# A change to a kernel

A Trainium2 kernel in raw Bass. Each change is traced through the code before it is run; then its result is given, and at the end why.

## The inputs

From the reference program:

~~~python
D_MODEL = 1024
BATCH = 1
SEQ = 256
DEPTH = 2
CHUNK = 64
PLE_DIM = 256
SSD_HEAD_DIM = 64
SSD_HEADS = D_MODEL // SSD_HEAD_DIM
SSD_INNER = SSD_HEADS * SSD_HEAD_DIM
SSD_GROUPS = 4
SSD_STATE = 128
SSD_CONV = 4
SSD_CONV_DIM = SSD_INNER + 2 * SSD_GROUPS * SSD_STATE
ATTN_HEAD_DIM = 64
ATTN_Q_HEADS = 16
ATTN_KV_HEADS = 4
ATTN_Q_WIDTH = ATTN_Q_HEADS * ATTN_HEAD_DIM
ATTN_KV_WIDTH = ATTN_KV_HEADS * ATTN_HEAD_DIM
ATTN_WINDOW = 128
WINDOW_CHUNKS = ATTN_WINDOW // CHUNK
ROPE_THETA = 10000.0
POOL_WINDOWS = (2, 4, 8, 16)
POOL_GROUPS = len(POOL_WINDOWS)
POOL_WIDTH = 1024
POOL_GROUP_DIM = POOL_WIDTH // POOL_GROUPS
N_BRANCHES = 3
BRANCH_WIDTH = 1024
IN_SIZES = (SSD_INNER, SSD_CONV_DIM, SSD_HEADS, ATTN_Q_WIDTH, ATTN_KV_WIDTH, ATTN_KV_WIDTH, POOL_WIDTH, N_BRANCHES * D_MODEL)
N_IN = SSD_INNER + SSD_CONV_DIM + SSD_HEADS + ATTN_Q_WIDTH + 2 * ATTN_KV_WIDTH + POOL_WIDTH + N_BRANCHES * D_MODEL
MOE_GROUPS = 4
MOE_EXPERTS_PER_GROUP = 4
~~~

The reference program's inputs, by name, type and shape:

~~~text
x: float32 [1, 256, 1024]
p: float32 [2, 1, 256, 256]
positions: int32 [1, 256]
w_in: float32 [2, 1024, 8720]
ssd_conv_w: float32 [2, 4, 2048]
ssd_conv_b: float32 [2, 2048]
ssd_dt_bias: float32 [2, 16]
ssd_a_log: float32 [2, 16]
ssd_d: float32 [2, 16]
ssd_norm_w: float32 [2, 1024]
attn_sinks: float32 [2, 16]
pool_w: float32 [2, 4, 256, 256]
pool_scale: float32 [2, 1024]
w_branch: float32 [2, 3, 1024, 1024]
w_out: float32 [2, 1024, 1024]
ln1_g: float32 [2, 1024]
ln1_b: float32 [2, 1024]
router_group_w: float32 [2, 1024, 4]
router_group_b: float32 [2, 4]
router_expert_w: float32 [2, 1024, 16]
router_expert_b: float32 [2, 16]
exp_w_gate: float32 [2, 4, 4, 1024, 256]
exp_w_up: float32 [2, 4, 4, 1024, 256]
exp_w_down: float32 [2, 4, 4, 256, 1024]
ln2_g: float32 [2, 1024]
ln2_b: float32 [2, 1024]
ple_w_proj: float32 [2, 256, 1024]
ple_w_gate: float32 [2, 1024, 1024]
ln3_g: float32 [2, 1024]
ln3_b: float32 [2, 1024]
~~~

## The kernel

This version passes the check below. Parts that the changes do not touch are left out, as marked.

~~~python
from contextlib import ExitStack
import numpy as np
import concourse.bass as bass
from concourse import mybir
F32 = mybir.dt.float32
F32R = mybir.dt.float32r
I32 = mybir.dt.int32
ALU = mybir.AluOpType
ACT = mybir.ActivationFunctionType
AX = mybir.AxisListType
P = 128
DEPTH, SEQ, D = 2, 256, 1024
TT = SEQ // P
KT = D // P
HALF = 512
PLE = 256
SSD_HEADS, SSD_P, SSD_GROUPS, SSD_N, SSD_CONV = 16, 64, 4, 128, 4
SSD_R = SSD_HEADS // SSD_GROUPS
GW = SSD_R * SSD_P
XBC = D + 2 * SSD_GROUPS * SSD_N
XBC_T = XBC // P
Q_HEADS, KV_HEADS, HD = 16, 4, 64
ROT = HD // 2
CHUNK = 64
POOL_WINDOWS = (2, 4, 8, 16)
MOE_G, MOE_E = 4, 4
NE = MOE_G * MOE_E
HID = 256
ALPHA = (2.0 * DEPTH) ** 0.25
EPS = 1e-5
NEG = -1e30
CAP = 96
COL_Z, COL_XBC = 0, D
COL_DT = COL_XBC + XBC
COL_Q = COL_DT + SSD_HEADS
COL_KV = COL_Q + Q_HEADS * HD
COL_PU = COL_KV + 2 * KV_HEADS * HD
COL_GATE = COL_PU + D
UNITS = (
# ... lines 40 to 48 left out
RING = 3
UNIT_W = 8 * HALF
NU = len(UNITS)
assert NU % RING == 0
UNIT_AT = {u: i for i, u in enumerate(UNITS)}
UNIT_DMAS = 2
SPLIT_KINDS = ("q", "kv", "pu", "xbc", "gate", "branch", "z", "out", "gu", "down", "ple_gate")
PIECES = 4
PIECE_W = UNIT_W // PIECES
HI_RING = 4
SPLIT_UNITS = [u for u in UNITS if u[0] in SPLIT_KINDS]
NPIECE = PIECES * len(SPLIT_UNITS)
assert NPIECE % HI_RING == 0
MOE_UNITS = [u for u in SPLIT_UNITS if u[0] in ("gu", "down")]
PIECE_AT = {u: PIECES * i for i, u in enumerate(SPLIT_UNITS)}
def remainder_on_pool(unit):
    if unit in (("q", 0), ("out", 0), ("ple_gate", 0)):
        return (1, 2, 3)
    return (1, 3) if unit[0] in ("q", "kv", "pu", "xbc") else (3,)
REMAINDER, REMAINDERS, MOE_REMAINDERS = [], {"dve": 0, "pool": 0}, {"dve": 0, "pool": 0}
# ... lines 69 to 74 left out
ROUNDS = [(0, 0), (1, 0), (0, 1), (1, 1)]
SSD_ROUNDS = [(g, c) for g in range(SSD_GROUPS) for c in range(TT)]
SSD_FILL = {1: ("z1", ("z", 1), 1), 3: ("g_att0", ("gate", 2), 0), 5: ("g_att1", ("gate", 3), 1),
# ... lines 78 to 80 left out
    def job(name, bank):
        jobs.append((name, bank))
    def pair(name, n):
        for t in range(TT):
            job((name, t), 2 * (n % 2) + t)
    def transposes(name):
        for t in range(TT):
            for j in range(2):
                job((name, t, j), 4 + 2 * t + j)
# ... lines 90 to 185 left out
JOBS = job_table()
NBANK = 8
JOB_AT, BANK_JOBS = {}, [0] * NBANK
# ... lines 189 to 201 left out
CONST_COLS = {}
_at = 0
for _n, _w in (("ident", P), ("inv", ROT), ("upto", P), ("after", P), ("mask0", P), ("mask1", 192),
               ("band0", 4 * BAND0), ("band1", 4 * P), ("weight4", 4), ("iota", CAP)):
    CONST_COLS[_n] = (_at, _w)
    _at += _w
NCONST = _at
NFIRST = P + ROT
def shape_constants():
# ... lines 211 to 229 left out
    c["weight4"] = np.broadcast_to(np.array([[4, 3, 2, 1]]), (P, 4))
    c["iota"] = np.broadcast_to(np.arange(CAP)[None, :], (P, CAP))
    out = np.zeros((P, NCONST), np.float32)
    for n, (o, w) in CONST_COLS.items():
        out[:, o:o + w] = c[n]
    return out
VEC_ROWS = SSD_CONV * XBC_T + XBC_T + KT + KT
V_CB = SSD_CONV * XBC_T
V_PS = V_CB + XBC_T
V_NW = V_PS + KT
ROWS = {"dt_bias": (0, 16), "a_log": (16, 16), "d": (32, 16), "sinks": (48, 16), "rb": (64, 20)}
RROW = 84
PARAM_INC = 10 * 16
ROUND = float(3 * 2 ** 22)
TWO_PI = (6.28125, 0.0019350051879882812, 3.019915981956753e-07)
PI_F = 3.1415925
COMBINE = 20
DVE_STEPS = 125
ROUNDED = 20 + KT + NE + 2 * MOE_G
def program(nc, x, p, positions, w_in, conv_w, conv_b, dt_bias, a_log, ssd_d, norm_w, sinks, pool_w,
            pool_scale, w_branch, w_out, ln1_g, ln1_b, rg_w, rg_b, re_w, re_b, w_gate, w_up, w_down,
            ln2_g, ln2_b, ple_proj, ple_gate, ln3_g, ln3_b, consts, out):
    with ExitStack() as ctx:
        def sb(name, shape, dt=F32):
            return ctx.enter_context(nc.sbuf_tensor(name, [P] + shape, dt))
        def sb_shared(*tensors):
            handles = []
            for i, (name, shape) in enumerate(tensors):
                last = i == len(tensors) - 1
                with nc.sbuf_tensor(name, [P] + shape, F32) if not last else ExitStack() as handle:
                    handles.append(sb(name, shape) if last else handle)
            return handles
        def sem(name):
            return ctx.enter_context(nc.semaphore(name))
        NS = MOE_G * CAP
# ... lines 265 to 286 left out
        E = p1_segs[:, 0:1024].rearrange("p (a r l) -> p a r l", a=2, r=SSD_R)
# ... lines 288 to 327 left out
        mv = sb("mv", [TT, 2])
        overflow = sb("overflow", [1], I32)
        rstd = sb("rstd", [2, TT])
        rt = sb("rt", [24, TT, 16])
# ... lines 332 to 334 left out
        bank = [ctx.enter_context(nc.psum_tensor(f"bank{i}", [P, HALF], F32)) for i in range(NBANK)]
        def const(name):
            o, w = CONST_COLS[name]
            return cst[:, o:o + w]
        ident, upto, after = const("ident"), const("upto"), const("after")
# ... lines 340 to 393 left out
        group_ready = sem("group_ready")
        flag_ready = sem("flag_ready")
        sel_ready = sem("sel_ready")
        silu_s = sem("silu_s")
        stored = sem("stored")
        passed_wait = sem("passed_wait")
        def full(name, L):
            b, k = JOB_AT[name]
            return bank_full[b], L * BANK_JOBS[b] + (k + 1)
        def free(name, L):
            b, k = JOB_AT[name]
            return bank_free[b], L * BANK_JOBS[b] + (k + 1)
        def taken(name, L):
            b, k = JOB_AT[name]
            return bank_free[b], L * BANK_JOBS[b] + (k + 2)
        def ps(name):
            return bank[JOB_AT[name][0]]
        def reduced(ap):
            return ap.bitcast(F32R)
        def piece(unit, i):
            whole, lo = (x[:, UNIT_AT[unit] % RING, :].rearrange("p (k n) -> p k n", k=KT) for x in (ring, weight_lo))
            hi = weight_hi[:, (PIECE_AT[unit] + i) % HI_RING, :]
            if unit[0] == "xbc":
                cols = slice(i * P, (i + 1) * P)
                return whole[:, :, cols], lo[:, :, cols], hi.rearrange("p (k n) -> p k n", k=KT)
            ks = slice(2 * i, 2 * i + 2)
            return whole[:, ks, :], lo[:, ks, :], hi.rearrange("p (k n) -> p k n", k=2)
        dt_lo = weight_lo[:, UNIT_AT[("dt", 0)] % RING, :].rearrange("p (k n) -> p k n", k=KT)[:, :, 0:SSD_HEADS]
        def split(unit, i, L):
            engine, k = REMAINDER[PIECE_AT[unit] + i]
            return remainder_ready[engine], L * REMAINDERS[engine] + (k + 1)
        def slot(unit):
            return ring[:, UNIT_AT[unit] % RING, :]
# ... lines 427 to 473 left out
        def _(pe):
            mm, tr = nc.tensor.matmul, nc.tensor.transpose
            def done(ins, name):
                ins.then_inc(bank_full[JOB_AT[name][0]], 1)
# ... lines 478 to 483 left out
            with pe.Fori(0, DEPTH) as L:
                def arrived(unit):
                    u = UNIT_AT[unit]
                    pe.wait_ge(unit_full[u % RING], L * (NU // RING * 32) + 32 * (u // RING + 1))
                def transposes(name, t, src, ready):
                    for j in range(2):
                        pe.wait_ge(ready[0], ready[1] + j if ready[0] is h_ready else ready[1])
                        pe.wait_ge(*free((name, t, j), L))
                        for i in range(4):
                            f = (4 * j + i) * P
                            last = tr(ps((name, t, j))[:, i * P:(i + 1) * P], src[:, t, f:f + P], ident)
                        done(last, (name, t, j))
                def product(out_, a, b, first, last, piece_done):
                    (ah, al), (bh, bl) = a, b
                    start = mm(out_, reduced(al), reduced(bh), start=first, stop=False)
                    middle = mm(out_, reduced(ah), reduced(bh), start=False, stop=False)
                    if piece_done:
                        middle.then_inc(piece_free, 1)
                    return start, mm(out_, reduced(ah), reduced(bl), start=False, stop=last)
                def token_piece(name, unit, t, i, lhs):
                    _, lo, hi = piece(unit, i)
                    for kk in range(2):
                        k = 2 * i + kk
                        cols = slice(t * P, (t + 1) * P)
                        start, last = product(
                            ps((name, t))[:, :], (lhs[0][:, k, cols], lhs[1][:, k, cols]), (hi[:, kk, :], lo[:, kk, :]),
                            k == 0, k == KT - 1, piece_done=t == TT - 1 and kk == 1)
                        if k == 0 and t == 0:
                            start.then_inc(unit_free, 1)
                        if k == KT - 1:
                            done(last, (name, t))
                def tokens(name, unit, lhs):
                    for t in range(TT):
                        pe.wait_ge(*free((name, t), L))
                    for i in range(PIECES):
                        pe.wait_ge(*split(unit, i, L))
                        for t in range(TT):
                            token_piece(name, unit, t, i, lhs)
# ... lines 522 to 553 left out
                def qk_transposes(t):
                    pe.wait_ge(qrot_ready, L * TT + (t + 1))
                    rot = G[:, t, :, :].rearrange("p a b -> p (a b)")
                    for n, name in enumerate((("qT", t, 0), ("qT", t, 1), ("kT", t))):
                        pe.wait_ge(*free(name, L))
                        for i in range(4):
                            last = tr(ps(name)[:, i * P:(i + 1) * P],
                                      rot[:, (4 * n + i) * P:(4 * n + i + 1) * P], ident)
                        done(last, name)
# ... lines 563 to 580 left out
                def probs_transposes(r):
                    t, half = ROUNDS[r]
                    pe.wait_ge(probs_ready, L * 4 + (r + 1))
                    for b in range(2 if t == 0 else 4):
                        name = ("PT", r, b)
                        pe.wait_ge(*free(name, L))
                        for i in range(4):
                            src = P0[:, 4 * b + i, :] if t == 0 else \
                                P1[:, 4 * (b // 2) + i, (b % 2) * P:(b % 2 + 1) * P]
                            last = tr(ps(name)[:, i * P:(i + 1) * P], src, ident)
                        done(last, name)
# ... lines 592 to 605 left out
                def h_transposed(name, t, i):
                    transposes(name, t, h, (h_ready, L * 12 + (4 * i + 2 * t + 1)))
# ... lines 608 to 687 left out
                def y(n):
                    g, c = SSD_ROUNDS[n]
                    pe.wait_ge(decay_ready, L * 8 + (n + 1))
                    pe.wait_ge(*free(("y", n), L))
                    for r in range(SSD_R):
                        hd = SSD_R * g + r
                        last = mm(ps(("y", n))[:, r * SSD_P:(r + 1) * SSD_P], E[:, n % 2, r, :],
                                  xdt[:, c, hd * SSD_P:(hd + 1) * SSD_P], start=True, stop=True)
                    if c == 1:
                        last = mm(ps(("y", n))[:, GW:2 * GW], cbm[:, g % 2, 2, :],
                                  xde[:, g * GW:(g + 1) * GW], start=True, stop=True)
                    done(last, ("y", n))
# ... lines 700 to 728 left out
                def merged_transposes(t):
                    transposes("mT", t, G[:, 0, :, :], (merged_ready, L * TT + (t + 1)))
# ... lines 731 to 742 left out
                def projection(t, *halves):
                    for j in halves or range(2):
                        name = ("proj", t, j)
                        pe.wait_ge(*free(name, L))
                        for k in range(2):
                            last = mm(ps(name)[:, :], pT[:, k, t * P:(t + 1) * P],
                                      wp[:, k, j * HALF:(j + 1) * HALF], start=k == 0, stop=k == 1)
                            if t + j + k == 0:
                                last.then_inc(unit_free, 1)
                        done(last, name)
# ... lines 753 to 775 left out
                def gate_up(e):
                    arrived(("gu", e))
                    w = slot(("gu", e)).rearrange("p (k n) -> p k n", k=KT)
                    for i, name in enumerate((("hg", e), ("hu", e))):
# ... lines 780 to 785 left out
                                if i + f + k == 0:
                                    last.then_inc(unit_free, 1)
                        done(last, name)
                def free_acc():
                    for t in range(TT):
                        for j in range(2):
                            pe.wait_ge(*free(("acc", t, j), L))
                pe.wait_ge(flag_ready, L + 1)
                pe.sem_inc(passed_wait, 1)
                with pe.If(pe.value_load(overflow[0:1, 0:1], min_val=0, max_val=1) == 0):
                    pe.wait_ge(sel_ready, L + 1)
                    for d in range(KT):
                        name = ("sorted", d)
                        pe.wait_ge(*free(name, L))
                        for t in range(TT):
                            last = mm(ps(name)[:, 0:NS], h[:, t, d * P:(d + 1) * P], sel[:, t, :],
                                      start=t == 0, stop=t == 1)
                        done(last, name)
                    pe.wait_ge(*taken(("sorted", KT - 1), L))
                    def gate_up_piece(e, i):
                        pe.wait_ge(*split(("gu", e), i, L))
                        _, lo, hi = piece(("gu", e), i)
                        slots = slice(e // MOE_E * CAP, (e // MOE_E + 1) * CAP)
                        for kk in range(2):
                            k = 2 * i + kk
                            start, last = product(ps(("hgu", e))[0:CAP, :], (hS[:, k, slots], hS_lo[:, k, slots]),
                                                  (hi[:, kk, :], lo[:, kk, :]), k == 0, k == KT - 1, kk == 1)
                            if k == 0:
                                start.then_inc(unit_free, 1)
                            if k == KT - 1:
                                done(last, ("hgu", e))
                    def expert_transposes(e):
                        pe.wait_ge(act_ready, L * NE + (e + 1))
                        pe.wait_ge(*free(("uT", e), L))
                        for k in range(2):
                            last = tr(ps(("uT", e))[:, k * CAP:(k + 1) * CAP], u_s[0:CAP, e % 2, k * P:(k + 1) * P],
                                      ident[0:CAP, 0:CAP])
                        done(last, ("uT", e))
                    def down_piece(e, i):
                        g, x, k = e // MOE_E, e % MOE_E, i % 2
                        unit = ("down", e - e % 2)
                        if k == 0:
                            pe.wait_ge(*taken(("uT", e), L))
                        pe.wait_ge(*split(unit, i, L))
                        _, lo, hi = piece(unit, i)
                        for j in range(2):
                            if x + k == 0:
                                pe.wait_ge(*free(("yg", g, j), L))
                            start, last = product(
                                ps(("yg", g, j))[0:CAP, :], (uT_hi[:, e % 2, k, :], uT_lo[:, e % 2, k, :]),
                                (hi[:, j, :], lo[:, j, :]), x + k == 0, x + k == MOE_E, j == 1)
                            if i + j == 0:
                                start.then_inc(unit_free, 1)
                            if x + k == MOE_E:
                                done(last, ("yg", g, j))
                    def slot_weights(g):
                        pe.wait_ge(combine_ready, L + 1)
                        pe.wait_ge(*free(("weight", g), L))
                        for t in range(TT):
                            last = mm(ps(("weight", g))[0:CAP, 0:MOE_E], sel[:, t, g * CAP:(g + 1) * CAP],
                                      rt[:, COMBINE, t, g * MOE_E:(g + 1) * MOE_E], start=t == 0, stop=t == 1)
                        done(last, ("weight", g))
                    def selection_transposes(g):
                        pe.wait_ge(*free(("back", g), L))
                        for t in range(TT):
                            last = tr(ps(("back", g))[0:CAP, t * P:(t + 1) * P],
                                      sel[:, t, g * CAP:(g + 1) * CAP], ident)
                        done(last, ("back", g))
                    for e in range(0, NE, 2):
                        pe.wait_ge(*free(("hgu", e), L))
                        for i in range(PIECES):
                            gate_up_piece(e, i)
                        pe.wait_ge(*free(("hgu", e + 1), L))
                        for i in range(PIECES):
                            gate_up_piece(e + 1, i)
                            if e == 0 and i < 2:
                                slot_weights(2 * i)
                                slot_weights(2 * i + 1)
                            elif e == 0:
                                selection_transposes(2 * i - 4)
                                selection_transposes(2 * i - 3)
                            if i == 2:
                                expert_transposes(e)
                        down_piece(e, 0)
                        expert_transposes(e + 1)
                        down_piece(e, 1)
                        down_piece(e + 1, 2)
                        down_piece(e + 1, 3)
                    free_acc()
                    for g in range(MOE_G):
                        pe.wait_ge(*taken(("yg", g, 1), L))
                        for t in range(TT):
                            for j in range(2):
                                rows_, cols = reduced(selT[0:CAP, g, t * P:(t + 1) * P]), slice(j * HALF, (j + 1) * HALF)
                                mm(ps(("acc", t, j))[:, :], rows_, reduced(yg_lo[g // 2][0:CAP, g % 2, cols]),
                                   start=g == 0, stop=False)
                                last = mm(ps(("acc", t, j))[:, :], rows_, reduced(yg[0:CAP, g, cols]),
                                          start=False, stop=g == MOE_G - 1)
                                if g == MOE_G - 1:
                                    done(last, ("acc", t, j))
                with pe.Else():
                    for e in range(0, NE, 2):
                        gate_up(e)
                        gate_up(e + 1)
                        if e == 0:
                            pe.wait_ge(combine_ready, L + 1)
                            for b in range(NE // 2):
                                pe.wait_ge(*free(("comb", b), L))
                                for i in range(2):
                                    x1 = 2 * b + i
                                    for t in range(TT):
                                        last = mm(ps(("comb", b))[:, i * SEQ + t * P:i * SEQ + (t + 1) * P],
                                                  rt[:, COMBINE, t, x1:x1 + 1].to_broadcast([P, P]), ident,
                                                  start=True, stop=True)
                                done(last, ("comb", b))
                            pe.sem_inc(bank_full[4], NE // 2)
                            pe.sem_inc(bank_full[5], NE // 2)
                            free_acc()
                        arrived(("down", e))
                        for i in range(2):
                            w = slot(("down", e))[:, i * 2048:(i + 1) * 2048].rearrange("p (k n) -> p k n", k=2)
                            pe.wait_ge(act_ready, L * NE + (e + i + 1))
                            for t in range(TT):
                                for j in range(2):
                                    for k in range(2):
                                        last = mm(ps(("acc", t, j))[:, :],
                                                  act_t[:, i, k * SEQ + t * P:k * SEQ + (t + 1) * P],
                                                  w[:, k, j * HALF:(j + 1) * HALF],
                                                  start=e + i + k == 0, stop=e + i + k == NE)
                                        if i + t + j + k == 0:
                                            last.then_inc(unit_free, 1)
                                    if e + i == NE - 1:
                                        done(last, ("acc", t, j))
                    pe.sem_inc(piece_free, PIECES * len(MOE_UNITS))
                tokens_in_turn("pg0", ("ple_gate", 0), h2, ("hT3", lambda t: h_transposed("hT3", t, 2)))
                tokens_in_turn("pg1", ("ple_gate", 1), h2)
        @block.scalar
        def _(act):
            def ev(out_, name, L, func=ACT.Copy, in_=None, last=True, **kw):
                ins = nc.scalar.activation(out_, ps(name)[:, :] if in_ is None else in_, func, **kw)
                if last:
                    ins.then_inc(bank_free[JOB_AT[name][0]], 1)
            act.dma_start(h[:, 1, :], x[0, P:2 * P, :]).then_inc(start_loads[1], 16)
            act.wait_ge(angles_ready, 1)
            nc.scalar.activation(sinT[:], ang[:, 2], ACT.Sin)
            nc.scalar.activation(cosT[:], ang[:, 3], ACT.Sin).then_inc(sines_done, 1)
            act.dma_start(cst[:, NFIRST:NCONST], consts[:, NFIRST:NCONST]).then_inc(const_loaded, 16)
            with act.Fori(0, DEPTH) as L:
                def evict_split(name, dst, t):
                    for j in range(2):
                        act.wait_ge(*full((name, t, j), L))
                        nc.scalar.activation(reduced(dst[:, 4 * j:4 * j + 4, t * P:(t + 1) * P]),
                                             ps((name, t, j)).rearrange("p (a b) -> p a b", a=4),
                                             ACT.Copy).then_inc(rounded, 1)
                def rounding(unit, pieces=range(PIECES)):
                    u = UNIT_AT[unit]
                    act.wait_ge(unit_full[u % RING], L * (NU // RING * 32) + 32 * (u // RING + 1))
                    for i in pieces:
                        whole, _, hi = piece(unit, i)
                        act.wait_ge(piece_free, L * NPIECE + (PIECE_AT[unit] + i + 1))
                        nc.scalar.activation(reduced(hi), whole, ACT.Copy).then_inc(piece_rounded, 1)
                def evict_transposed(name, dst):
                    for t in range(TT):
                        for j in range(2):
                            act.wait_ge(*full((name, t, j), L))
                            ev(dst[:, 4 * j:4 * j + 4, t * P:(t + 1) * P], (name, t, j), L,
                               in_=ps((name, t, j)).rearrange("p (a b) -> p a b", a=4))
                def evict_pair(name, n, dst, func):
                    for t in range(TT):
                        act.wait_ge(*full((name, t), L))
                        ev(dst[:, t, n * HALF:(n + 1) * HALF], (name, t), L, func)
                def xbc(n):
                    for b in range(2):
                        act.wait_ge(*full((f"xbc{n}", b), L))
                        if n >= 2 and b == 0:
                            act.wait_ge(conv_done, L * 4 + (n - 1))
                        ev(xin[:, n % 2, 2 * b:2 * b + 2, 3:3 + SEQ], (f"xbc{n}", b), L,
                           in_=ps((f"xbc{n}", b)).rearrange("p (a b) -> p a b", a=2))
                def silu(n):
                    act.wait_ge(conv_done, L * 4 + (n + 1))
                    v = xconv[:, 4 * n:4 * n + 4, :]
                    nc.scalar.activation(v, v, ACT.Silu).then_inc(silu_done, 1)
                def exp_scores(r):
                    t, _ = ROUNDS[r]
                    act.wait_ge(scores_ready, L * 4 + (r + 1))
                    v = P0[:, :, :] if t == 0 else P1[:, :, CHUNK:SEQ]
                    nc.scalar.activation(amax[:, 3 + (r % 2), :], amax[:, 1 + (r % 2), :], ACT.Exp)
                    nc.scalar.activation(v, v, ACT.Exp).then_inc(exp_done, 1)
                def probs_values(r):
                    t, half = ROUNDS[r]
                    for b in range(2 if t == 0 else 4):
                        act.wait_ge(*full(("PT", r, b), L))
                        o = PTs[:, 0, b] if t == 0 else PTs[:, b // 2, b % 2]
                        ev(o.rearrange("p a b -> p (a b)"), ("PT", r, b), L)
                    for g in range(2):
                        act.wait_ge(*full(("PV", r, g), L))
                        v = ps(("PV", r, g))[0:HD, :].rearrange("p (a b c) -> p a b c", a=2, b=2)
                        f = 4 * half + 2 * g
                        for b in range(2):
                            ev(attT[b * HD:(b + 1) * HD, f:f + 2, t * P:(t + 1) * P], ("PV", r, g), L,
                               in_=v[:, :, b, :], last=b == 1)
                rounding(("q", 0), (0,))
                evict_split("hT1", hT, 0)
                rounding(("q", 0), (1, 2, 3))
                evict_split("hT1", hT, 1)
                rounding(("q", 1))
                rounding(("kv", 0))
                rounding(("pu", 0))
                rounding(("pu", 1))
                evict_pair("pu0", 0, xtok, ACT.Copy)
                rounding(("xbc", 0))
                evict_pair("pu1", 1, xtok, ACT.Copy)
                for t in range(TT):
                    for j in range(2):
                        act.wait_ge(*full(("qT", t, j), L))
                        ev(qT[:, 4 * j:4 * j + 4, t * P:(t + 1) * P], ("qT", t, j), L,
                           in_=ps(("qT", t, j)).rearrange("p (a b) -> p a b", a=4))
                    act.wait_ge(*full(("kT", t), L))
                    ev(kT[:, :, t * P:(t + 1) * P], ("kT", t), L,
                       in_=ps(("kT", t)).rearrange("p (a b) -> p a b", a=4))
                rounding(("xbc", 1))
                xbc(0)
                rounding(("xbc", 2), (0, 1))
                xbc(1)
                pooled = xdt[:, :, :].rearrange("p a b -> p (a b)")
                for j in range(4):
                    act.wait_ge(*full(("pooled", j), L))
                    ev(pooled[:, j * HALF:(j + 1) * HALF], ("pooled", j), L)
                    if j == 1:
                        rounding(("xbc", 2), (2, 3))
                silu(0)
                rounding(("xbc", 3))
                xbc(2)
# ... lines 1019 to 1102 left out
                def ln_sqrt(i, t):
                    act.wait_ge(var_ready, L * 6 + (2 * i + t + 1))
                    nc.scalar.activation(rstd[:, 0, t:t + 1], mv[:, t, 1:2], ACT.Sqrt).then_inc(sqrt_done, 1)
# ... lines 1106 to 1118 left out
                def act_s_free(e):
                    if e >= 2:
                        act.wait_ge(act_ready, L * NE + (e - 1))
                act.wait_ge(flag_ready, L + 1)
                act.sem_inc(passed_wait, 1)
                with act.If(act.value_load(overflow[0:1, 0:1], min_val=0, max_val=1) == 0):
                    rounding(("gu", 0), (0, 1))
                    for d in range(KT):
# ... lines 1127 to 1131 left out
                    def silu_gate(e):
                        act.wait_ge(*full(("hgu", e), L))
                        act_s_free(e)
                        nc.scalar.activation(gate_s[0:CAP, e % 2, :], ps(("hgu", e))[0:CAP, 0:HID],
                                             ACT.Silu).then_inc(silu_s, 1)
                    def slot_weights(g):
                        act.wait_ge(*full(("weight", g), L))
                        ev(weight_s[0:CAP, MOE_E * g:MOE_E * (g + 1)], ("weight", g), L,
                           in_=ps(("weight", g))[0:CAP, 0:MOE_E])
                    def selection(g):
                        act.wait_ge(*full(("back", g), L))
                        ev(reduced(selT[0:CAP, g, :]), ("back", g), L, in_=ps(("back", g))[0:CAP, 0:SEQ])
                    def group_rounded(g, j):
                        act.wait_ge(*full(("yg", g, j), L))
                        nc.scalar.activation(reduced(yg[0:CAP, g, j * HALF:(j + 1) * HALF]),
                                             ps(("yg", g, j))[0:CAP, :], ACT.Copy).then_inc(rounded, 1)
                    def expert_rounded(e):
                        act.wait_ge(*full(("uT", e), L))
                        nc.scalar.activation(reduced(uT_hi[:, e % 2]),
                                             ps(("uT", e))[:, 0:2 * CAP].rearrange("p (k s) -> p k s", k=2),
                                             ACT.Copy).then_inc(rounded, 1)
                    for e in range(0, NE, 2):
# ... lines 1154 to 1211 left out
        def _(pool):
            with nc.allow_non_contiguous_dma(reason="256 positions, once"):
                pool.dma_start(posi[:], positions[0].rearrange("(t p) -> p t", p=P)).then_inc(pos_loaded, 16)
            with pool.Fori(0, DEPTH) as L:
                def remainders(unit):
                    for i in remainder_on_pool(unit):
                        whole, lo, hi = piece(unit, i)
                        pool.wait_ge(piece_rounded, L * NPIECE + (PIECE_AT[unit] + i + 1))
                        nc.gpsimd.tensor_tensor(reduced(lo), whole, hi, ALU.subtract).then_inc(remainder_ready["pool"], 1)
# ... lines 1221 to 1223 left out
                T = XBC_T
# ... lines 1225 to 1239 left out
                def ln_params(i, g, b):
                    pool.wait_ge(lnp_free, L * 3 + (i + 1))
                    pool.sem_inc(passed_wait, 1)
                    for j, v in enumerate((g, b)):
                        pool.dma_start(lnp[:, j, :], v[L].unsqueeze(0).broadcast_to([P, D])).then_inc(lnp_full, 16)
# ... lines 1245 to 1270 left out
                ln_params(1, ln2_g, ln2_b)
                pool.wait_ge(flag_ready, L + 1)
                pool.sem_inc(passed_wait, 1)
                with pool.If(pool.value_load(overflow[0:1, 0:1], min_val=0, max_val=1) == 0):
                    for unit in MOE_UNITS:
                        remainders(unit)
# ... lines 1277 to 1282 left out
        def _(dve):
            V = nc.vector
            steps = [0]
            def link(ins, base):
                steps[0] += 1
                ins.then_inc(dve_step, 1)
                dve.wait_ge(dve_step, base + steps[0])
            def frees(ins, name):
                ins.then_inc(bank_free[JOB_AT[name][0]], 1)
# ... lines 1292 to 1298 left out
            link(last, 0)
            link(V.tensor_scalar(ang[:, 1], ang[:, 0], float(1 / (2 * np.pi)), None, ALU.mult), 0)
            link(V.tensor_scalar(ang[:, 1], ang[:, 1], ROUND, None, ALU.add), 0)
            link(V.tensor_scalar(ang[:, 1], ang[:, 1], -ROUND, None, ALU.add), 0)
# ... lines 1303 to 1307 left out
            link(V.tensor_scalar(ang[:, 2], ang[:, 2], PI_F, -PI_F, ALU.min, ALU.max), 0)
            link(V.tensor_scalar(ang[:, 3], ang[:, 2], float(np.pi / 2), None, ALU.add), 0)
            link(V.tensor_scalar(ang[:, 1], ang[:, 3], PI_F, float(-2 * np.pi), ALU.is_gt, ALU.mult), 0)
            link(V.tensor_tensor(ang[:, 3], ang[:, 3], ang[:, 1], ALU.add), 0)
            V.tensor_scalar(ang[:, 3], ang[:, 3], PI_F, -PI_F, ALU.min, ALU.max).then_inc(angles_ready, 1)
# ... lines 1313 to 1317 left out
            with dve.Fori(0, DEPTH) as L:
                steps[0] = 0
                base = L * DVE_STEPS + setup_steps
                def lk(ins):
                    link(ins, base)
                def rope(name, t, dsts):
                    n = dsts[0].shape[1]
                    v = ps(name)[:, 0:n * HD].rearrange("p (h a d) -> p h a d", a=2, d=ROT)
                    A = tA[:, 0:n * HD].rearrange("p (h a d) -> p h a d", a=2, d=ROT)
                    B = tB[:, 0:n * HD].rearrange("p (h a d) -> p h a d", a=2, d=ROT)
# ... lines 1328 to 1338 left out
                def remainders(unit, pieces=range(PIECES)):
                    for i in pieces:
                        if i in remainder_on_pool(unit):
                            continue
                        whole, lo, hi = piece(unit, i)
                        dve.wait_ge(piece_rounded, L * NPIECE + (PIECE_AT[unit] + i + 1))
                        V.tensor_tensor(reduced(lo), whole, hi, ALU.subtract).then_inc(remainder_ready["dve"], 1)
                split_jobs = [0]
                def rounded_job():
                    split_jobs[0] += 1
                    dve.wait_ge(rounded, L * ROUNDED + split_jobs[0])
                def transposed_remainder(name, hi, lo, t):
                    for j in range(2):
                        rounded_job()
                        block_ = (slice(None), slice(4 * j, 4 * j + 4), slice(t * P, (t + 1) * P))
                        frees(V.tensor_tensor(reduced(lo[block_]), ps((name, t, j)).rearrange("p (a b) -> p a b", a=4),
                                              hi[block_], ALU.subtract), (name, t, j))
# ... lines 1356 to 1419 left out
                def normalise(r):
                    t, _ = ROUNDS[r]
                    w = P if t == 0 else 192
                    buf = P0[:, :, :] if t == 0 else P1[:, :, CHUNK:SEQ]
                    dve.wait_ge(exp_done, L * 4 + (r + 1))
                    lk(V.tensor_reduce(amax[:, 5, :], buf, AX.X, ALU.add))
                    lk(V.tensor_tensor(amax[:, 5, :], amax[:, 5, :], amax[:, 3 + (r % 2), :], ALU.add))
                    lk(V.reciprocal(amax[:, 6, :], amax[:, 5, :]))
                    V.tensor_tensor(buf, buf, amax[:, 6, :].unsqueeze(2).broadcast_to([P, 8, w]),
                                    ALU.mult).then_inc(probs_ready, 1)
# ... lines 1430 to 1486 left out
                def gated(name, n, g):
                    for t in range(TT):
                        gate = G[:, g, t, n * HALF:(n + 1) * HALF]
                        dve.wait_ge(*full((name, t), L))
                        frees(V.tensor_tensor(gate, gate, ps((name, t))[:, :], ALU.mult), (name, t))
# ... lines 1492 to 1497 left out
                def heads(ap):
                    return ap.rearrange("p (h d) -> p h d", d=SSD_P)
# ... lines 1500 to 1543 left out
                sq = xdt
                dve.wait_ge(*taken(("z1", 1), L))
                for t in range(TT):
                    last = V.tensor_tensor(xtok[:, t, :], xtok[:, t, :], zs[:, t, :], ALU.mult)
                lk(last)
                gated("b_att0", 0, 1)
                remainders(("gate", 0), (0, 1))
                for t in range(TT):
                    last = V.tensor_tensor(sq[:, t, :], xtok[:, t, :], xtok[:, t, :], ALU.mult)
                lk(last)
                lk(V.tensor_reduce(gss[:, 2], sq[:, :, :].rearrange("p t (g d) -> p t g d", g=SSD_GROUPS), AX.X, ALU.add))
                V.tensor_scalar(gss[:, 0], gss[:, 2], 1.0 / GW, EPS, ALU.mult, ALU.add).then_inc(gy_ms, 1)
                remainders(("gate", 0), (2, 3))
                gated("b_att1", 1, 1)
                dve.wait_ge(gy_sqrt, L + 1)
                lk(V.reciprocal(gss[:, 2], gss[:, 1]))
                for t in range(TT):
                    v = xtok[:, t, :].rearrange("p (g d) -> p g d", g=SSD_GROUPS)
                    V.tensor_tensor(v, v, gss[:, 2, t, :].unsqueeze(2).broadcast_to([P, SSD_GROUPS, GW]),
                                    ALU.mult).then_inc(ssd_ready, 1)
                remainders(("gate", 1))
                for t in range(TT):
                    for j in range(2):
                        rounded_job()
                        for i in range(4):
                            f = 4 * j + i
                            cols = slice(t * P, (t + 1) * P)
                            ins = V.scalar_tensor_tensor(out=reduced(yT_lo[:, f, cols]),
                                                         in0=ps(("yT", t, j))[:, i * P:(i + 1) * P],
                                                         scalar=vecT[:, V_NW + f:V_NW + f + 1], in1=yT[:, f, cols],
                                                         op0=ALU.mult, op1=ALU.subtract)
                        frees(ins, ("yT", t, j))
                    remainders(("branch", 0), (0,) if t == 0 else (1, 2, 3))
                dve.wait_ge(merge_step, L + 1)
                dve.wait_ge(*taken(("g_ssd1", 1), L))
                remainders(("branch", 1))
                gated("b_ssd0", 0, 1)
                for t in range(TT):
                    if t == 1:
                        remainders(("out", 0))
                        transposed_remainder("mT", hT, hT_lo, 0)
                    name = ("b_ssd1", t)
                    gate = G[:, 1, t, HALF:D]
                    dve.wait_ge(*full(name, L))
                    frees(V.tensor_tensor(gate, gate, ps(name)[:, :], ALU.mult), name)
                    dve.wait_ge(*taken(name, L))
                    V.tensor_tensor(G[:, 0, t, :], G[:, 0, t, :], G[:, 1, t, :], ALU.add).then_inc(merged_ready, 1)
                transposed_remainder("mT", hT, hT_lo, 1)
                remainders(("out", 1))
                def moments(t):
                    for j in range(2):
                        last = V.bn_stats(stats[:, t, j, :], h[:, t, j * HALF:(j + 1) * HALF])
                    lk(last)
                    dve.sem_inc(passed_wait, 1)
                    lk(V.bn_aggr(mv[:, t, :], stats[:, t, :, :].rearrange("p a b -> p (a b)")))
                    V.tensor_scalar(mv[:, t, 1:2], mv[:, t, 1:2], EPS, None, ALU.add).then_inc(var_ready, 1)
                def normalised(i, t):
                    if t == 0:
                        dve.wait_ge(lnp_full, L * 96 + 32 * (i + 1))
                    dve.wait_ge(sqrt_done, L * 6 + (2 * i + t + 1))
                    V.reciprocal(rstd[:, 1, t:t + 1], rstd[:, 0, t:t + 1])
                    for j in range(2):
                        v, cols = h[:, t, j * HALF:(j + 1) * HALF], slice(j * HALF, (j + 1) * HALF)
                        lk(V.scalar_tensor_tensor(out=v, in0=v, scalar=mv[:, t, 0:1], in1=lnp[:, 0, cols],
                                                  op0=ALU.subtract, op1=ALU.mult))
                        V.scalar_tensor_tensor(out=v, in0=v, scalar=rstd[:, 1, t:t + 1], in1=lnp[:, 1, cols],
                                               op0=ALU.mult, op1=ALU.add).then_inc(h_ready, 1)
                    if t == 1:
                        dve.wait_ge(h_ready, L * 12 + (4 * i + 8))
                        dve.sem_inc(lnp_free, 1)
                def residual(names, t, first=0):
                    for j, name in enumerate(names, first):
                        dve.wait_ge(*full(name, L))
                        d = h[:, t, j * HALF:(j + 1) * HALF]
                        frees(V.scalar_tensor_tensor(out=d, in0=d, scalar=ALPHA, in1=ps(name)[:, :],
                                                     op0=ALU.mult, op1=ALU.add), name)
                    dve.wait_ge(*taken(name, L))
                residual([("out0", 0)], 0)
                residual([("out0", 1)], 1)
                for t in range(TT):
                    residual([("out1", t)], t, 1)
                    moments(t)
                    normalised(0, t)
                R = [rt[:, i] for i in range(24)]
                dve.wait_ge(*full("router", L))
                lg = ps("router")[:, 0:40].rearrange("p (t n) -> p t n", t=TT)
                V.tensor_tensor(R[0][:, :, 0:4], lg[:, :, 0:4], rows[:, 64:68].unsqueeze(1).broadcast_to([P, TT, 4]), ALU.add)
                frees(V.tensor_tensor(R[1], lg[:, :, 4:20], rows[:, 68:84].unsqueeze(1).broadcast_to([P, TT, 16]),
                                      ALU.add), "router")
                dve.wait_ge(*taken("router", L))
                dve.sem_inc(params_free, 1)
                def bc(ap, n):
                    return ap.broadcast_to([P, TT, n])
                def first_max(src, m, tmp, hot):
                    lk(V.tensor_tensor(tmp[:, :, 0:4], src, bc(m, 4), ALU.is_equal))
                    lk(V.tensor_tensor(tmp[:, :, 0:4], tmp[:, :, 0:4],
                                       weight4.unsqueeze(1).broadcast_to([P, TT, 4]), ALU.mult))
                    lk(V.tensor_reduce(tmp[:, :, 4:5], tmp[:, :, 0:4], AX.X, ALU.max))
                    lk(V.tensor_tensor(hot, tmp[:, :, 0:4], bc(tmp[:, :, 4:5], 4), ALU.is_equal))
                gmax = R[4][:, :, 0:1]
                lk(V.tensor_reduce(gmax, R[0][:, :, 0:4], AX.X, ALU.max))
                V.tensor_tensor(R[2][:, :, 0:4], R[0][:, :, 0:4], bc(gmax, 4), ALU.subtract).then_inc(rexp_in, 1)
                first_max(R[0][:, :, 0:4], gmax, R[5], R[6][:, :, 0:4])
                dve.sem_inc(group_ready, 1)
                gl = R[7].rearrange("p t (g e) -> p t g e", g=MOE_G)
                lk(V.tensor_tensor(gl, R[1].rearrange("p t (g e) -> p t g e", g=MOE_G),
                                   R[6][:, :, 0:4].unsqueeze(3).broadcast_to([P, TT, MOE_G, MOE_E]), ALU.mult))
                es = R[8][:, :, 0:4]
                lk(V.tensor_reduce(es, R[7].rearrange("p t (g e) -> p t e g", g=MOE_G), AX.X, ALU.add))
                dve.wait_ge(*full("rank", L))
                cnt = ps("rank")[:, 0:12].rearrange("p (t g) -> p t g", g=MOE_G)
                lk(V.tensor_tensor(R[21][:, :, 0:4], R[6][:, :, 0:4], cnt[:, 0:2, :], ALU.mult))
                lk(V.tensor_scalar(R[21][:, :, 0:4], R[21][:, :, 0:4], -1.0, None, ALU.add))
                frees(V.tensor_reduce(R[22][:, 0, 0:1], cnt[:, 2, :], AX.X, ALU.max), "rank")
                dve.wait_ge(*taken("rank", L))
                V.tensor_scalar(overflow[:], R[22][:, 0, 0:1], float(CAP), None, ALU.is_gt).then_inc(flag_ready, 1)
                for t in range(TT):
                    last = V.tensor_tensor(sel[:, t, :].rearrange("p (g s) -> p g s", g=MOE_G),
                                           const("iota").unsqueeze(1).broadcast_to([P, MOE_G, CAP]),
                                           R[21][:, t, 0:4].unsqueeze(2).broadcast_to([P, MOE_G, CAP]), ALU.is_equal)
                last.then_inc(sel_ready, 1)
                m1, m2 = R[9][:, :, 0:1], R[10][:, :, 0:1]
                lk(V.tensor_reduce(m1, es, AX.X, ALU.max))
                first_max(es, m1, R[5], R[13][:, :, 0:4])
                lk(V.scalar_tensor_tensor(out=R[14][:, :, 0:4], in0=R[13][:, :, 0:4], scalar=NEG, in1=es,
                                          op0=ALU.mult, op1=ALU.add))
                lk(V.tensor_reduce(m2, R[14][:, :, 0:4], AX.X, ALU.max))
                V.tensor_tensor(R[11][:, :, 0:1], m2, m1, ALU.subtract).then_inc(rexp_in, 1)
                first_max(R[14][:, :, 0:4], m2, R[5], R[15][:, :, 0:4])
                dve.wait_ge(rexp_out, L * 2 + 2)
                lk(V.tensor_reduce(R[16][:, :, 0:1], R[3][:, :, 0:4], AX.X, ALU.add))
                lk(V.reciprocal(R[16][:, :, 1:2], R[16][:, :, 0:1]))
                lk(V.tensor_scalar(R[17][:, :, 0:1], R[12][:, :, 0:1], 1.0, None, ALU.add))
                lk(V.reciprocal(R[17][:, :, 1:2], R[17][:, :, 0:1]))
                lk(V.tensor_tensor(R[17][:, :, 2:3], R[17][:, :, 1:2], R[16][:, :, 1:2], ALU.mult))
                lk(V.tensor_tensor(R[17][:, :, 3:4], R[17][:, :, 2:3], R[12][:, :, 0:1], ALU.mult))
                V.tensor_tensor(R[18][:, :, 0:4], R[13][:, :, 0:4], bc(R[17][:, :, 2:3], 4), ALU.mult)
                lk(V.tensor_tensor(R[19][:, :, 0:4], R[15][:, :, 0:4], bc(R[17][:, :, 3:4], 4), ALU.mult))
                lk(V.tensor_tensor(R[18][:, :, 0:4], R[18][:, :, 0:4], R[19][:, :, 0:4], ALU.add))
                for t in range(TT):
                    last = V.tensor_tensor(rt[:, COMBINE, t, :].rearrange("p (g e) -> p g e", g=MOE_G),
                                           R[6][:, t, 0:4].unsqueeze(2).broadcast_to([P, MOE_G, MOE_E]),
                                           R[18][:, t, 0:4].unsqueeze(1).broadcast_to([P, MOE_G, MOE_E]), ALU.mult)
                last.then_inc(combine_ready, 1)
                dve.wait_ge(flag_ready, L + 1)
                dve.sem_inc(passed_wait, 1)
                with dve.If(dve.value_load(overflow[0:1, 0:1], min_val=0, max_val=1) == 0):
                    remainders(("gu", 0), (0,))
                    for d in range(KT):
                        rounded_job()
                        frees(V.tensor_tensor(reduced(hS_lo[:, d, :]), ps(("sorted", d))[:, 0:NS], hS[:, d, :],
                                              ALU.subtract), ("sorted", d))
                        if d < 3:
                            remainders(("gu", 0), (1 + d,))
                    def expert(e):
                        dve.wait_ge(silu_s, L * NE + (e + 1))
                        dve.wait_ge(*taken(("weight", e // MOE_E), L))
                        name = ("hgu", e)
                        frees(V.scalar_tensor_tensor(out=u_s[0:CAP, e % 2, :], in0=ps(name)[0:CAP, HID:2 * HID],
                                                     scalar=weight_s[0:CAP, e:e + 1], in1=gate_s[0:CAP, e % 2, :],
                                                     op0=ALU.mult, op1=ALU.mult), name)
                        dve.wait_ge(*taken(name, L))
                        dve.sem_inc(act_ready, 1)
                    def expert_remainder(e):
                        rounded_job()
                        frees(V.tensor_tensor(reduced(uT_lo[:, e % 2]),
                                              ps(("uT", e))[:, 0:2 * CAP].rearrange("p (k s) -> p k s", k=2),
                                              uT_hi[:, e % 2], ALU.subtract), ("uT", e))
                    def group_remainder(g):
                        for j in range(2):
                            rounded_job()
                            cols = slice(j * HALF, (j + 1) * HALF)
                            frees(V.tensor_tensor(reduced(yg_lo[g // 2][0:CAP, g % 2, cols]), ps(("yg", g, j))[0:CAP, :],
                                                  yg[0:CAP, g, cols], ALU.subtract), ("yg", g, j))
                    for e in range(0, NE, 2):
                        remainders(("gu", e + 1), (0, 1, 2))
                        if e >= 2 and e % MOE_E == 0:
                            group_remainder(e // MOE_E - 1)
                        remainders(("gu", e + 1), (3,))
                        expert(e)
                        remainders(("down", e), (0,))
                        expert_remainder(e)
                        remainders(("down", e), (1,))
                        expert(e + 1)
                        remainders(("down", e), (2, 3))
                        expert_remainder(e + 1)
                        if e < NE - 2:
                            remainders(("gu", e + 2))
                        else:
                            group_remainder(MOE_G - 1)
                with dve.Else():
                    for e in range(NE):
                        u = act_t[:, e % 2, :]
                        dve.wait_ge(*taken(("hg", e), L))
                        dve.wait_ge(*full(("hu", e), L))
                        frees(V.tensor_tensor(u, act_s[:, e % 2, :], ps(("hu", e))[:, :], ALU.mult), ("hu", e))
                        dve.wait_ge(*taken(("hu", e), L))
                        dve.wait_ge(*taken(("comb", e // 2), L))
                        u2 = u.rearrange("p (f s) -> p f s", f=2)
                        V.tensor_tensor(u2, u2, comb[:, e, :].unsqueeze(1).broadcast_to([P, 2, SEQ]),
                                        ALU.mult).then_inc(act_ready, 1)
                    dve.sem_inc(remainder_ready["dve"], MOE_REMAINDERS["dve"])
                assert split_jobs[0] == ROUNDED - 4
                remainders(("ple_gate", 0))
                residual([("acc", 0, 0), ("acc", 0, 1)], 0)
                moments(0)
                residual([("acc", 1, 0)], 1)
                normalised(1, 0)
                residual([("acc", 1, 1)], 1, 1)
                moments(1)
                transposed_remainder("hT3", hT, hT_lo, 0)
                normalised(1, 1)
                transposed_remainder("hT3", hT, hT_lo, 1)
                remainders(("ple_gate", 1))
                assert split_jobs[0] == ROUNDED
                for j in range(2):
                    for t in range(TT):
                        dve.wait_ge(*taken((f"pg{j}", t), L))
                        g = G[:, 0, t, j * HALF:(j + 1) * HALF]
                        lk(V.tensor_tensor(g, g, xtok[:, t, j * HALF:(j + 1) * HALF], ALU.mult))
                        d = h[:, t, j * HALF:(j + 1) * HALF]
                        lk(V.scalar_tensor_tensor(out=d, in0=d, scalar=ALPHA, in1=g, op0=ALU.mult, op1=ALU.add))
                        if j == 1:
                            moments(t)
                            normalised(2, t)
                assert steps[0] == DVE_STEPS, f"DVE_STEPS = {steps[0]}"
_INS = ["x", "p", "positions", "w_in", "ssd_conv_w", "ssd_conv_b", "ssd_dt_bias", "ssd_a_log", "ssd_d",
        "ssd_norm_w", "attn_sinks", "pool_w", "pool_scale", "w_branch", "w_out", "ln1_g", "ln1_b",
        "router_group_w", "router_group_b", "router_expert_w", "router_expert_b", "exp_w_gate",
        "exp_w_up", "exp_w_down", "ln2_g", "ln2_b", "ple_w_proj", "ple_w_gate", "ln3_g", "ln3_b"]
def kernel(**inputs):
    import concourse.bacc as bacc
    from concourse.bass_utils import run_bass_kernel_spmd
    nc = bacc.Bacc("TRN2", target_bir_lowering=False, num_devices=1)
    arrays, args = {}, []
    for name in _INS + ["consts"]:
        a = shape_constants() if name == "consts" else np.ascontiguousarray(inputs[name])
        arrays[f"in_{name}"] = a
        args.append(nc.dram_tensor(f"in_{name}", a.shape, mybir.dt.from_np(a.dtype), kind="ExternalInput").ap())
    args.append(nc.dram_tensor("out_h", (1, SEQ, D), F32, kind="ExternalOutput").ap())
    program(nc, *args)
    return run_bass_kernel_spmd(nc, [arrays], core_ids=[0]).results[0]["out_h"]
~~~

## The check

Each version is built for the chip and then run in the instruction-level simulator with its race detector on. The run must end, and the outputs must be finite and agree with the reference within bounds. A version can fail by a data race, a semaphore race, a deadlock, NaN or inf, wrong values, a read of memory that it has not written, or a refusal by the build. The simulator fills memory that was never written with NaN and refuses most reads of bytes that still belong to an earlier tile.

## Change 1, to the kernel above

~~~diff
--- before.py
+++ after.py
@@ -1656,7 +1656,7 @@
                 lk(V.tensor_scalar(R[21][:, :, 0:4], R[21][:, :, 0:4], -1.0, None, ALU.add))
                 frees(V.tensor_reduce(R[22][:, 0, 0:1], cnt[:, 2, :], AX.X, ALU.max), "rank")
                 dve.wait_ge(*taken("rank", L))
-                V.tensor_scalar(overflow[:], R[22][:, 0, 0:1], float(CAP), None, ALU.is_gt).then_inc(flag_ready, 1)
+                V.tensor_scalar(overflow[:], R[22][:, 0, 0:1], 75.0, None, ALU.is_gt).then_inc(flag_ready, 1)
                 for t in range(TT):
                     last = V.tensor_tensor(sel[:, t, :].rearrange("p (g s) -> p g s", g=MOE_G),
                                            const("iota").unsqueeze(1).broadcast_to([P, MOE_G, CAP]),
~~~

### Trace

1. The only hunk replaces `float(CAP)`, 96.0, with `75.0` in the `tensor_scalar` that writes `overflow`. It keeps the input `R[22][:, 0, 0:1]`, the int32 `[P, 1]` output, the `is_gt` and the increment of `flag_ready`. No shape, bank or semaphore changes. Indirectly it alters which arm of the four `If(... == 0)` blocks runs.

2. Is the immediate legal? The scalar is an fp32 immediate, which the Trainium skill gives as the form of VectorE immediates. The result remains 0 or 1, inside `min_val=0, max_val=1`. Closed.

3. Does a largest group count up to 75 still work? `sel` compares ranks 0 to 74 with `iota` 0 to 95, so each token has a slot. `CAP` stays 96 in `NS`, `hS` and `selT`. That arm is untouched.

4. What changes for counts 76 to 96? Those layers now take `Else`. 256 tokens over four groups average 64, so a maximum above 75 is plausible in either layer, and the dense arm must be sound. All four printed engines load the same flag after `flag_ready >= L + 1`, so they choose alike.

5. Dense values. `comb` multiplies a broadcast column of `rt[:, COMBINE, t, x1]` by `ident`, so every partition receives the token weights. DVE forms `act_s * hu`, then multiplies by `comb[:, e, :]`. For `acc`, `start` is true only at e=i=k=0 and `stop` at 14+1+1 = 16 = `NE`. All 16 experts accumulate once and unselected ones have weight zero. The result suits `residual` exactly as the grouped one does.

6. Is `act_t[:, e % 2]` overwritten while PE reads it? For e=2, DVE waits `full(("hu", 2))`, which PE signals after `down` for experts 0 and 1 in program order. The skill's TensorE page says matmuls complete in program order. For e=14 the same holds against expert 12. Between the two writes of `u`, `taken(("hu", e), L)` waits for the first one. Ordered.

7. Semaphores on PE. `act_ready` receives one increment per expert in both arms, so `L * NE + (e + 1)` remains exact across a mixed pair of layers. `unit_free` gets one per gu unit (`i + f + k == 0`) and one per down unit (`i + t + j + k == 0`). The grouped arm also gives one each: `k == 0`, and `i + j == 0`. `piece_free` is made up by `PIECES * len(MOE_UNITS)`. The grouped arm signals once per piece in `product`, the same total.

8. Bank counts. Grouped jobs without `acc`: 8 sorted + 16 hgu + 16 uT + 8 yg + 4 weight + 4 back = 56. Dense: 16 hg + 16 hu + 8 comb = 40. The gap of 16 equals `NE // 2` on each of `bank_full[4]` and `bank_full[5]`.

9. Can those `sem_inc`s run ahead of an unfinished `comb` matmul? The Trainium skill warns that a sequencer increment is no completion signal. It would matter if `comb` lived in bank 4 or 5. The totals fit uT alone there, with comb matching weight plus back elsewhere, but `job_table` is partly left out, so placement is not proved. The matching `bank_free` credit is unprinted too.

10. DVE's other counters. Neither arm has an `lk`, so `DVE_STEPS` is independent of the arm. `remainder_ready["dve"]` gets `MOE_REMAINDERS["dve"]`, which the `ple_gate` waits then need. `rounded` must advance by 8 + 16 + 8 = 32 for `hT3`; that credit, with those of `silu_s`, `piece_rounded` and the pool count, belongs to `Else` lines that are left out.

11. `sel_ready` has no printed dense waiter, but DVE increments it once in every layer, so a later grouped layer sees L+1. `combine_ready` is incremented before DVE branches, and dense PE waits for it before reading `rt`.

12. Does the next layer rewrite `overflow` too soon? DVE reaches it only after `full("rank", L)`. PE produces that after passing its own flag load, and the output and next-layer chains need the other engines' work after theirs. No early overwrite appears.

13. Weighing: the lower threshold is always inside capacity, and the newly reachable dense arm balances wherever it prints. The riskiest access is the rewrite of `act_t`, closed by `dve.wait_ge(*full(("hu", e), L))`. What remains is unseen dense ScalarE and pool bookkeeping. The forecast is a pass.

Verdict before the run: it passes the check (chance of passing: 80 in 100).

### Result

The version failed with a semaphore race.

~~~text
SemaphoreRace: PE (I-4607) increments semaphore 118:bank_full4 from 62 to 70 and is not ordered after Activation (I-7158)'s wait for it >= 62, which can be met by PE (I-4587) (incremented it to 62) and also by this update: on hardware the wait may pass after either.
~~~

## Trying a fix

Step 9 raised this fault but left it open: PE's `pe.sem_inc(bank_full[4], NE // 2)` is 62 to 70, and I-4587, which reached 62, is likely a `comb` matmul. The repair must put both credits after Activation's wait; waiting for the last two `comb` evictions does.

~~~diff
--- before.py
+++ after.py
@@ -899,4 +899,6 @@
                                                   start=True, stop=True)
                                 done(last, ("comb", b))
+                            for b in (NE // 2 - 2, NE // 2 - 1):
+                                pe.wait_ge(*taken(("comb", b), L))
                             pe.sem_inc(bank_full[4], NE // 2)
                             pe.sem_inc(bank_full[5], NE // 2)
~~~

Each new wait passes only after one of the last two `comb` evictions; if Activation evicts the `comb` jobs in order, these follow its waits on banks 4 and 5, so neither credit can stand in for an unfinished `comb` matmul. No count changes. A deadlock needs Activation to want PE's `down` products before its last `comb` evictions, which is unlikely. The larger risk is the left-out `bank_free` credit: if it follows those evictions without a wait, a second race could appear there. Chance of passing: 66 in 100.

The patched version passed the check.

The run confirms that PE's two new waits close the reported race and that no other fault shows; the patched version was not run on a chip. It does not confirm the placement of `comb`, guessed from left-out lines, nor how the `bank_free` credit is ordered. The lines in which Activation evicts `comb` are left out too, but the printed `Else` of DVE only waits for those evictions, and Pool cannot access PSUM.

Two sentences of the try were too narrow. The credits need not come after Activation's wait: placing them after the completion of the matmuls that the wait counts is also safe. A deadlock could also have come from Activation wanting any other PE work that follows the new waits, such as `("hg", 2)`, before its last `comb` evictions.

The patch cures the fault and keeps the 75.0 threshold. It gives up PE issuing its credits while those evictions are pending.

## Why change 1 failed

By the settled rule for a wait for at least a count, an increment that it did not count is safe if ordered after the wait, or after the increments that the wait counted. PE's bulk credit had neither order. Before the change the threshold of 96 likely kept the dense arm, where the credit stands, from running.

A chip could be harmed (not run). The Trainium skill's PSUM page says a sequencer increment may fire while a prior matmul is in flight. With I-4587 unfinished the count could go 61 + 8 = 69, and Activation would read an unfinished bank.

The trace in hindsight. Step 9 reached the right lines and asked a right question, then left it open: "It would matter if `comb` lived in bank 4 or 5." The totals that fit `uT` alone there do not exclude another placement, as the step itself said.

The printed order was the warning. The credit follows the `comb` loop directly, with no wait in between. The `free` wait of each `comb` job, inside the loop, vouches for earlier jobs in that bank, not for the job itself, so the last `comb` job in a bank is left uncovered.

Step 8's totals say nothing about order. Step 13 then said the dense arm "balances" and named the rewrite of `act_t` as the riskiest access. Its list of what remained held only ScalarE and pool bookkeeping, passing over PE's own credit, which step 9 had left open, so its forecast of a pass was false.

To carry over. When a change makes a rarely taken arm run, check each increment there, a bulk `sem_inc` credit above all: for every wait on that semaphore that does not count the increment but that it could help to meet, either the wait must be known to have passed, or the increments that it counts to have landed, before this increment is made. Equal totals at the end do not show this.
